# A change to a kernel

A Trainium2 kernel in Tile. Each change is traced through the code before it is run; then its result is given, and at the end why.

## The inputs

From the reference program:

~~~python
D_MODEL = 1024
BATCH = 1
SEQ = 256
DEPTH = 2
D_FF = 2816
FFN_RES_SCALE = 0.5
RMS_EPS = 1e-6
PLE_DIM = 256
QBLK = 128
A_HEADS = 8
A_KV_HEADS = 2
A_GROUP = A_HEADS // A_KV_HEADS
A_HEAD_DIM = 64
WINDOW = 128
B_HEADS = 8
B_Q_LORA = 256
B_KV_LORA = 128
B_NOPE_DIM = 64
B_ROPE_DIM = 32
B_V_DIM = 64
ROPE_THETA = 10000.0
C_HEADS = 16
C_HEAD_DIM = 64
FORGET_BIAS_CENTER = 3.0
N_EVEN = (DEPTH + 1) // 2
N_ODD = DEPTH // 2
EVEN_IN_SPLITS = (A_HEADS * A_HEAD_DIM, A_KV_HEADS * A_HEAD_DIM, A_KV_HEADS * A_HEAD_DIM, B_Q_LORA, B_KV_LORA, B_ROPE_DIM)
EVEN_IN_DIM = A_HEADS * A_HEAD_DIM + 2 * A_KV_HEADS * A_HEAD_DIM + B_Q_LORA + B_KV_LORA + B_ROPE_DIM
EVEN_MIX_DIM = A_HEADS * A_HEAD_DIM + B_HEADS * B_V_DIM
ODD_MIX_DIM = C_HEADS * C_HEAD_DIM
ODD_IN_DIM = 3 * ODD_MIX_DIM + C_HEADS
DEPTH_2 = 1
N_MEM = 256
EPS = 1e-6
NEG = -1e30
MOBA_HEADS = 8
MOBA_HD = 64
MOBA_WIDTH = MOBA_HEADS * MOBA_HD
MOBA_BLOCK = 256
MOBA_TOPK = 3
Q_CHUNK = 128
GMLP_GROUPS = 8
def setup_inputs(seed=0):
    out = dict(first_inputs(seed))
    for name, value in second_inputs(seed + 1).items():
        if name != "x":
            out[name + "_2"] = value
    return out
def setup_inputs(seed=0):
    import zlib
    import numpy as np
    out = dict(_drawn_inputs(seed))
    spreads = {}
    factors = {'ple_norm': 2.811,
     'ev_sinks': 3.7,
     'ev_cq_norm': 4.412,
     'ev_ckv_norm': 3.123,
     'norm_mix_g_2': 4.866,
     'gmlp_norm_g_2': 8.0,
     'norm_xa_g_2': 8.0,
     'norm_mem_g_2': 8.0,
     'norm_ffn_g_2': 30.88,
     'final_g_2': 31.968}
    for name, (base, spread) in spreads.items():
        noise = np.random.default_rng([zlib.crc32(name.encode()), seed]).standard_normal(out[name].shape)
        drawn = base * np.exp(spread * noise) if base else spread * noise
        out[name] = __import__('jax').numpy.asarray(drawn.astype(out[name].dtype))
    for name, factor in factors.items():
        out[name] = (out[name] * factor).astype(out[name].dtype)
    return out
~~~

## The kernel

This version passes the check below. Parts that the changes do not touch are left out, as marked.

~~~python
import numpy as np
import concourse.bass as bass
import concourse.tile as tile
from concourse import mybir
F = mybir.dt.float32
R = mybir.dt.float32r
I32 = mybir.dt.int32
U32 = mybir.dt.uint32
AF = mybir.ActivationFunctionType
OP = mybir.AluOpType
AX = mybir.AxisListType
D = 1024
S = 256
FF = 2816
NCH = FF // 256
EPS = 1e-6
NEG = -1e30
PIECE = 1024
NHL = 7
NRAW = 4
LAG = 5.2
# ... lines 22 to 28 stand in the diff
         "ffa_norm1", "mix_norm1", "ffb_norm1", "ple_norm1",
         "norm_mix_g_2", "norm_xa_g_2", "norm_mem_g_2", "norm_ffn_g_2"]
class Unit:
    __slots__ = ("blocks", "cost", "fn", "piece", "views")
    def __init__(self, fn, cost, blocks=()):
        self.fn, self.cost, self.blocks = fn, cost, list(blocks)
        self.piece = None
def cut(x, w):
    return x.rearrange("p (a b) -> p a b", b=w)
def gap(cost):
    return Unit(None, cost)
class Body:
    def __init__(self, tc, ap):
        self.tc, self.nc, self.ap = tc, tc.nc, ap
        self.ev, self.od, self.xa, self.m2, self.pe = {}, {}, {}, {}, {}
    def sb(self, shape, dt, tag, bufs=1):
        return self.pool.tile(shape, dt, name=tag, tag=tag, bufs=bufs)
    def slot(self, tag, bufs, n, dt=F):
        return self.sb([128, n], dt, tag, bufs)
    def short(self, dt=F):
        return self.slot("s", 10, 512, dt)
    def ps(self, shape, tag):
        bufs = 2 if tag[0] == "a" else 1
        full = self.psum.tile([128, 512], F, name=tag, tag=tag, bufs=bufs)
        n = int(np.prod(shape[1:]))
        v = full[:shape[0], :n]
        if len(shape) == 3:
            v = v.rearrange("p (a b) -> p a b", a=shape[1])
        elif len(shape) == 4:
            v = v.rearrange("p (a b c) -> p a b c", a=shape[1], b=shape[2])
        return v
    def mm3(self, out, xh, xl, wh, wl, start, stop):
        t = self.nc.tensor
        t.matmul(out, xh, wh, start=start, stop=False)
        t.matmul(out, xh, wl, start=False, stop=False)
        t.matmul(out, xl, wh, start=False, stop=stop)
    def lin(self, t, key, nk, cols, getx, tag, done, group=None):
        w = sum(c[1] for c in cols)
        per = group or max(1, PIECE // w)
        st = {}
        for k0 in range(0, nk, per):
            ks = list(range(k0, min(nk, k0 + per)))
            def fn(wv, ks=ks):
                if ks[0] == 0:
                    st["ps"] = self.ps([128, w], tag)
                for (wh, wl), k in zip(wv, ks):
                    xh, xl = getx(k)
                    self.mm3(st["ps"], xh, xl, wh, wl, k == 0, k == nk - 1)
                if ks[-1] == nk - 1:
                    done(st["ps"])
            yield Unit(fn, 3 * w * len(ks) / 2400.0, [(key, k, tuple(cols)) for k in ks])
    def lin2(self, t, key, nk, getx, tags, done, last_split=True):
        st = {}
        n = nk - 2 if last_split else nk
        for k in range(n):
            def fn(wv, k=k):
                if k == 0:
                    st[0], st[1] = self.ps([128, 512], tags[0]), self.ps([128, 512], tags[1])
                xh, xl = getx(k)
                for hf in range(2):
                    self.mm3(st[hf], xh, xl, wv[hf][0], wv[hf][1], k == 0, k == nk - 1)
                if k == nk - 1:
                    done(0, st[0])
                    done(1, st[1])
# ... lines 93 to 96 left out
            def fn(wv, hf=hf):
                if nk == 2:
                    st[hf] = self.ps([128, 512], tags[hf])
                for i, k in enumerate((nk - 2, nk - 1)):
                    xh, xl = getx(k)
                    self.mm3(st[hf], xh, xl, wv[i][0], wv[i][1], k == 0, k == nk - 1)
                done(hf, st[hf])
# ... lines 104 to 116 left out
    def split_T(self, src, n, dh, dl, tag, gain=None, scale=None):
# ... lines 118 to 121 left out
        if gain is None:
            if scale is None:
                nc.scalar.activation(dh, tp, AF.Copy)
                nc.vector.tensor_tensor(dl, tp, dh.bitcast(F), op=OP.subtract)
            else:
                nc.scalar.activation(dh, tp, AF.Copy, scale=scale)
                nc.vector.scalar_tensor_tensor(dl, tp, scale, dh.bitcast(F), op0=OP.mult, op1=OP.subtract)
        else:
            for j in range(n):
                nc.scalar.activation(dh[:, j, :], tp[:, j, :], AF.Copy, scale=gain[:, j:j + 1])
# ... lines 132 to 146 left out
            def fn(_):
                if hf == 0:
                    (newx or self.new_x)(t)
                s = self.h[t] if src is None else src(t)
                self.split_T(s[:, 512 * hf:512 * hf + 512], 4, self.xH[t][:, 4 * hf:4 * hf + 4, :],
                             self.xL[t][:, 4 * hf:4 * hf + 4, :], f"{'pm'[hf]}{t}",
                             gain=self.gcols[:, gi + 4 * hf:gi + 4 * hf + 4])
                if hf == 1:
                    ss = self.sumsq(s, 1024)
                    self.rs[t] = self.sb([128, 1], F, f"{rname}{t}", 2)
                    self.rsqrt(ss, 1024, self.rs[t])
# ... lines 158 to 162 left out
    def ffn(self, t, key, normname):
# ... lines 164 to 168 left out
        def gu(c):
# ... lines 170 to 175 left out
            return list(self.lin(t, key + "gu", 8, [(256 * c, 256), (FF + 256 * c, 256)], self.getx(t), f"m{t}", done))
# ... lines 177 to 183 left out
                def fn(wv, i=i):
                    if c == 0 and i == 0:
                        acc[0], acc[1] = self.ps([128, 512], f"a{t}"), self.ps([128, 512], f"a{t}")
                    if last and i == 0:
                        tr(c)
                    h, l = aT[c]
                    for j in range(2):
                        k, hf = (j, i) if last else (i, j)
                        self.mm3(acc[hf], h[:, k, :], l[:, k, :], wv[j][0], wv[j][1],
                                 c == 0 and k == 0, last and k == 1)
                    if last:
                        hs = self.h[t][:, 512 * i:512 * i + 512]
                        nc.vector.scalar_tensor_tensor(hs, acc[i], 0.5, hs, op0=OP.mult, op1=OP.add)
# ... lines 197 to 205 left out
                def fn(wv, f0=f0, c=c):
                    tr(c - 1)
                    f0(wv)
# ... lines 209 to 213 left out
    def ple(self, t, i):
        nc = self.nc
        pp = {}
        def load(_):
# ... lines 218 to 221 left out
            nc.scalar.activation(pp["H"], raw, AF.Copy)
# ... lines 223 to 226 left out
        ns = list(self.norm(t, f"ple_norm{i}"))
# ... lines 228 to 243 left out
    def attn(self, t, nh, nk, qk, v, hd, out, scale, mask=None, sink=None, cq=None, ptags=("p", "m")):
# ... lines 245 to 250 left out
            def fn(_):
                hb = G if nk == 1 else 2
                s = [cut(self.short(), 256) for _ in range(2)]
                sm = self.sb([128, 6, G], F, "sm", 4)
                mx, neg, den = sm[:, 0], sm[:, 1], sm[:, 2]
                for b in range(0, G, hb):
                    ps = self.ps([128, hb, K], f"a{t}")
                    for j in range(hb):
                        q, ks = qk(g * G + b + j)
                        for c, kk in enumerate(ks):
                            nc.tensor.matmul(ps[:, j, 128 * c:128 * c + 128], q, kk, start=True, stop=True)
                    for j in range(hb):
                        m, o, i = mask(g * G + b + j), s[(b + j) // 2][:, (b + j) % 2, :K], ps[:, j, :]
                        if m is None:
                            m = self.mask[:, :128].unsqueeze(1).to_broadcast([128, nk, 128])
                            o, i = cut(o, 128), cut(i, 128)
                        nc.vector.tensor_tensor_reduce(
                            out=o, in0=i, in1=m, op0=OP.add, op1=OP.max, scale=scale, scalar=-3e38,
                            accum_out=mx[:, b + j:b + j + 1])
                if sink is not None:
                    nc.vector.tensor_tensor(mx, mx, sink(g), op=OP.max)
                if cq is not None:
                    nc.vector.tensor_tensor(sm[:, 3], mx, cq(g), op=OP.add)
                    nc.vector.tensor_tensor(neg, cq(g), sm[:, 3], op=OP.subtract)
                else:
                    nc.vector.tensor_scalar(neg, mx, -1.0, None, op0=OP.mult)
                for j in range(G):
                    e = s[j // 2][:, j % 2, :K]
                    nc.scalar.activation(e, e, AF.Exp, bias=neg[:, j:j + 1], accum_out=den[:, j:j + 1])
                if sink is not None:
                    nc.gpsimd.tensor_tensor(sm[:, 3], sink(g), mx, op=OP.subtract)
                    nc.scalar.activation(sm[:, 4], sm[:, 3], AF.Exp)
                    nc.gpsimd.tensor_tensor(den, den, sm[:, 4], op=OP.add)
                nc.vector.reciprocal(sm[:, 5], den)
                st[g] = (s, sm)
            return Unit(fn, 1.7 if nk == 2 else 1.7)
        def trans(g):
            def fn(_):
                s, sm = st[g]
                hb = 4 // nk
                pT = []
                for i, b in enumerate(range(0, G, hb)):
                    tp = self.ps([128, hb, nk, 128], f"{ptags[i % len(ptags)]}{t}")
                    for j in range(hb):
                        for c in range(nk):
                            nc.tensor.transpose(tp[:, j, c, :], s[(b + j) // 2][:, (b + j) % 2, 128 * c:128 * c + 128],
                                                self.ident)
                    p = self.sb([128, 512], F, "pTs", 4).rearrange("p (a b c) -> p a b c", a=hb, b=nk)
                    if i % 2:
                        nc.vector.tensor_copy(p, tp)
                    else:
                        nc.scalar.activation(p, tp, AF.Copy)
                    pT.append(p)
                st[g] = (pT, sm)
            return Unit(fn, 1.0)
        def pv(g):
            def fn(_):
                pT, sm = st.pop(g)
                hb = 4 // nk
                po = self.ps([128, G, hd], f"{ptags[0]}{t}")
                for j in range(G):
                    vs = v(g * G + j)
                    for c in range(nk):
                        nc.tensor.matmul(po[:, j, :], pT[j // hb][:, j % hb, c, :], vs[c], start=c == 0, stop=c == nk - 1)
                nc.vector.tensor_tensor(out(g), po, sm[:, 5].unsqueeze(2).to_broadcast([128, G, hd]), op=OP.mult)
# ... lines 316 to 329 left out
        sb = cs[:, 1].unsqueeze(1).to_broadcast([128, nh, half])
# ... lines 331 to 335 left out
    def heads_T(self, src, w, n, dst, tag):
# ... lines 337 to 340 left out
        nc.scalar.activation(dst, tp[:w], AF.Copy)
# ... lines 342 to 346 left out
    def even(self, t):
        nc = self.nc
        yield from self.norm(t, "mix_norm0")
        V = self.ev.setdefault(t, {})
        def e0(ps):
            V["kt"] = self.slot("KT", 2, 2048)
# ... lines 353 to 364 left out
            nc.scalar.activation(V["e0"], ps, AF.Copy, scale=self.rs[t])
# ... lines 366 to 372 left out
        def e1(ps):
            nc.scalar.activation(V["ak"], ps[:, :128], AF.Copy, scale=self.rs[t])
            nc.scalar.activation(V["av"], ps[:, 128:], AF.Copy, scale=self.rs[t])
        def e2(ps):
            nc.scalar.activation(V["aq"], ps, AF.Copy, scale=self.rs[t])
# ... lines 378 to 383 left out
        us = list(self.lin(t, "ev_in", 8, [(672, 512)], self.getx(t), f"m{t}", e2))
# ... lines 385 to 391 left out
        def uq0(ps):
            nc.scalar.activation(V["qcat"][:, :, :64], ps.rearrange("p (h d) -> p h d", h=8), AF.Copy, scale=V["rq"])
        def uq1(ps):
            qr = V["qr"]
            nc.scalar.activation(qr, ps, AF.Copy, scale=V["rq"])
# ... lines 397 to 400 left out
        def kv(hf, ps):
            if hf == 0:
                nc.scalar.activation(V["kcat"][:, :, :64], ps.rearrange("p (h d) -> p h d", h=8), AF.Copy,
                                     scale=V["rkv"])
            else:
                nc.scalar.activation(V["v"], ps, AF.Copy, scale=V["rkv"])
# ... lines 407 to 412 left out
        a = list(self.attn(
# ... lines 414 to 417 left out
            def fn(_):
                if nm == "qcat":
                    V["qcatT", hf] = cut(self.short(), 128)
                    d = V["qcatT", hf]
                else:
                    d = V["kcatT"][:, 4 * hf:4 * hf + 4, :]
                self.heads_T(V[nm][:, 4 * hf:4 * hf + 4, :], 96, 4, d[:96], f"p{t}")
# ... lines 425 to 433 left out
            def fn(_):
                if hf == 0:
                    self.new_x(t)
                self.split_T(O()[:, 512 * hf:512 * hf + 512], 4, self.xH[t][:, 4 * hf:4 * hf + 4, :],
                             self.xL[t][:, 4 * hf:4 * hf + 4, :], f"m{t}")
            return Unit(fn, 0.5)
        b = list(self.attn(
# ... lines 441 to 456 left out
    def odd(self, t):
        nc = self.nc
        yield from self.norm(t, "mix_norm1")
        V = self.od.setdefault(t, {})
# ... lines 461 to 468 left out
        fu = list(self.lin(t, "od_in", 8, [(3072, 16)], self.getx(t), f"p{t}", fdone, group=8))
        yield from fu
        def cat(nm, hf, w):
            def done(ps):
# ... lines 473 to 476 left out
                nc.scalar.activation(V[nm][:, 8 * hf:8 * hf + 8, :64], ps.rearrange("p (h d) -> p h d", h=8), AF.Copy,
                                     scale=self.rs[t])
            return done
        def vdone(hf):
            def done(ps):
                if hf == 0:
                    V["v"] = self.slot("V", 2, 1024)
                nc.scalar.activation(V["v"][:, 512 * hf:512 * hf + 512], ps, AF.Copy, scale=self.rs[t])
# ... lines 485 to 495 left out
        def catT(nm, g):
            def fn(_):
                if nm == "q":
                    V["qT", g] = cut(self.slot("qT", 4, 512), 128)
                    d = V["qT", g]
                else:
                    if g == 0:
                        V["kT"] = cut(self.slot("KT", 2, 2048), 128)
                    d = V["kT"][:, 4 * g:4 * g + 4, :]
                self.heads_T(V[nm][:, 4 * g:4 * g + 4, :], 65, 4, d[:65], f"p{t}")
# ... lines 506 to 509 left out
        us = list(self.lin(t, "od_in", 8, [(0, 512)], self.getx(t), f"m{t}", cat("q", 0, 65)))
        us += list(self.lin(t, "od_in", 8, [(512, 512)], self.getx(t), f"m{t}", cat("q", 1, 65)))
# ... lines 512 to 515 left out
        us = list(self.lin(t, "od_in", 8, [(2048, 512)], self.getx(t), f"m{t}", vdone(0)))
        us += list(self.lin(t, "od_in", 8, [(2560, 512)], self.getx(t), f"m{t}", vdone(1)))
# ... lines 518 to 522 left out
        b = list(self.attn(
# ... lines 524 to 528 left out
            def fn(_):
                if hf == 0:
                    self.new_x(t)
                self.split_T(O()[:, 512 * hf:512 * hf + 512], 4, self.xH[t][:, 4 * hf:4 * hf + 4, :],
                             self.xL[t][:, 4 * hf:4 * hf + 4, :], f"m{t}")
# ... lines 534 to 545 left out
    def memkv(self, t):
        nc = self.nc
        V = self.xa.setdefault(t, {})
# ... lines 549 to 559 left out
            def fn(_):
                self.split_T(V["mem"][:, 512 * hf:512 * hf + 512], 4, *V["m"][hf], f"p{t}",
                             gain=self.gcols[:, gi + 4 * hf:gi + 4 * hf + 4])
            return fn
        def kdone(ps):
            V["kn"] = cut(self.sb([128, 512], F, "rope", 2), 128)
            nc.scalar.activation(V["kn"].rearrange("p a b -> p (a b)"), ps, AF.Copy, scale=V["rm"])
        def vdone(ps):
            nc.scalar.activation(V["v"], ps, AF.Copy, scale=V["rm"])
# ... lines 569 to 572 left out
        us = list(self.lin(t, "xa_kv", 8, [(512, 512)], x, f"m{t}", vdone))
        return ([Unit(load, 0.0)], [Unit(half(0), 0.5), Unit(half(1), 0.5)],
                list(self.lin(t, "xa_kv", 8, [(0, 512)], x, f"m{t}", kdone)), us[:1] + [Unit(kT, 0.5)] + us[1:])
    def fin1(self, t):
        nc = self.nc
        def fn(_):
            fin_g = self.slot("E", 2, 1024)
            self.row(fin_g, "final_norm", 1024)
            ss = self.sumsq(self.h[t], 1024)
            r = self.sb([128, 1], F, "rf", 2)
            self.rsqrt(ss, 1024, r)
            for hf in range(2):
                hs = self.h[t][:, 512 * hf:512 * hf + 512]
                nc.vector.scalar_tensor_tensor(hs, hs, r, fin_g[:, 512 * hf:512 * hf + 512], op0=OP.mult, op1=OP.mult)
        yield Unit(fn, 0.0)
    def mix2(self, t):
        nc = self.nc
        V = self.m2.setdefault(t, {})
        yield from self.norm(t, "norm_mix_g_2")
        x = self.getx(t)
        def qk(nm):
            def done(ps):
                if nm == "k":
                    V["c1"], V["c2"] = self.slot("C1", 2, 1040), self.slot("C2", 2, 1040)
                    V["kt"], V["vs"] = self.slot("KT", 2, 2048), self.slot("V", 2, 1024)
# ... lines 598 to 603 left out
                nc.scalar.activation(raw, ps, AF.Copy, scale=self.rs[t])
# ... lines 605 to 609 left out
            def fn(_):
                self.heads_T(V[nm].rearrange("p (n w) -> p n w", n=4), 128, 4, V[nm + "T"], f"p{t}")
            return Unit(fn, 0.5)
        def vdone(ps):
            nc.scalar.activation(V["v"], ps, AF.Copy, scale=self.rs[t])
# ... lines 615 to 632 left out
        a = list(self.attn(
# ... lines 634 to 636 left out
        gv = list(self.lin(t, "in2", 8, [(2048, 512)], x, f"m{t}", gelu("v_")))
# ... lines 638 to 664 left out
        for nm, c0 in (("ga", 2560), ("gb", 3584)):
            for hf in range(2):
                us += list(self.lin(t, "in2", 8, [(c0 + 512 * hf, 512)], x, f"m{t}", gate(nm, hf)))
# ... lines 668 to 684 left out
            def fn(_):
                if hf == 0:
                    self.new_x(t)
                self.split_T(V["ga"][:, 512 * hf:512 * hf + 512], 4, self.xH[t][:, 4 * hf:4 * hf + 4, :],
                             self.xL[t][:, 4 * hf:4 * hf + 4, :], f"{'pm'[hf]}{t}", scale=0.5)
# ... lines 690 to 694 left out
        us = list(self.lin2(t, "out2", 8, self.getx(t), (f"a{t}", f"a{t}"), self.residual(t)))
        yield us[0]
        yield from mload
        yield from us[1:5]
        yield from mT
        yield from us[5:]
        yield self.mark(t, "mix2")
        yield from self.cross(t, mk, mv)
    def cross(self, t, mk, mv):
        nc = self.nc
        V = self.xa[t]
        ns = list(self.norm(t, "norm_xa_g_2"))
        yield from mk
        yield from ns[1:3]
        yield from mv
        def qdone(ps):
            w = self.slot("E", 2, 1024)
            V["q"], V["qT"] = cut(w[:, :512], 128), cut(w[:, 512:], 128)
            nc.scalar.activation(V["q"].rearrange("p a b -> p (a b)"), ps, AF.Copy, scale=self.rs[t])
        yield from self.lin(t, "xa_q", 8, [(0, 512)], self.getx(t), f"m{t}", qdone)
        yield gap(0.7)
        def qT(_):
            self.heads_T(V["q"], 128, 4, V["qT"], f"p{t}")
        yield Unit(qT, 0.5)
        yield gap(0.7)
        O = self.sb_later(V, "out", [128, 1024], "ao", 2)
        a = list(self.attn(
            t, 4, 2, lambda h: (V["qT"][:, h, :], [self.xa[c]["kT"][:, h, :] for c in range(2)]),
            lambda h: [self.xa[c]["v"][:, 128 * h:128 * h + 128] for c in range(2)],
            128, lambda g: cut(O()[:, :512], 128), 128.0 ** -0.5, mask=lambda h: None))
        yield a[0]
        yield gap(3.0)
        yield a[1]
        yield gap(1.0)
        yield a[2]
        yield gap(1.0)
        def oT(_):
            self.new_x(t)
            self.split_T(O()[:, :512], 4, self.xH[t][:, :4], self.xL[t][:, :4], f"p{t}")
        yield Unit(oT, 0.5)
        yield gap(1.0)
        yield from self.lin2(t, "xa_o", 4, self.getx(t), (f"a{t}", f"a{t}"), self.residual(t))
    def units(self, t):
        for i in range(2):
            yield from self.ffn(t, f"ffa{i}", f"ffa_norm{i}")
            yield self.mark(t, f"ffa{i}")
            yield from (self.even(t) if i == 0 else self.odd(t))
            yield self.mark(t, f"mix{i}")
            yield from self.ffn(t, f"ffb{i}", f"ffb_norm{i}")
            if i == 0 and t == 1:
                yield Unit(self.stage2, 0.0)
            yield self.mark(t, f"ffb{i}")
            yield from self.ple(t, i)
            yield self.mark(t, f"ple{i}")
        yield from self.fin1(t)
        yield self.mark(t, "fin1")
        yield from self.mix2(t)
        yield self.mark(t, "xa")
# ... lines 753 to 760 stand in the diff
        pass
    def weights(self, units):
        self.pieces = []
        cur = 0
        for u in units[0]:
            if not u.blocks:
                continue
            w = sum(sum(c[1] for c in b[2]) for b in u.blocks)
            assert w <= PIECE
            if not self.pieces or cur + w > PIECE:
                self.pieces.append([])
                cur = 0
            u.piece = (len(self.pieces) - 1, cur)
            self.pieces[-1] += u.blocks
            cur += w
        it = iter([u for u in units[0] if u.blocks])
        for u in units[1]:
            if u.blocks:
                o = next(it)
                assert o.blocks == u.blocks
                u.piece = o.piece
        self.widths = [sum(sum(c[1] for c in b[2]) for b in p) for p in self.pieces]
        self.offs = np.concatenate([[0], np.cumsum([128 * w for w in self.widths])]).tolist()
        self.items = []
        for j in range(128 + DAHEAD):
            if j >= DAHEAD:
                self.items.append(("U", j - DAHEAD))
            if j < 128:
                self.items.append(("D", j))
        n = len(self.pieces)
        self.slots = [p % NHL for p in range(n)] + [m % NP for m in range(len(self.items))]
        last = {}
        self.prev = []
        for p, sl in enumerate(self.slots):
            self.prev.append(last.get(sl, -1))
            last[sl] = p
    def pack(self, get):
        out = np.empty(self.offs[-1], np.float32)
        for p, off, n in zip(self.pieces, self.offs, self.widths):
            v = out[off:off + 128 * n].reshape(128, n)
            c = 0
            for key, k, cols in p:
                for c0, w in cols:
                    v[:, c:c + w] = get(key)[128 * k:128 * k + 128, c0:c0 + w]
                    c += w
        return out
    def load_piece(self, p):
        n = len(self.pieces)
        if p < n:
            w, off = self.widths[p], self.offs[p]
            src = self.ap["ws"][off:off + 128 * w].rearrange("(p w) -> p w", w=w)
        else:
            w = PIECE
            kind, j = self.items[p - n]
            src = self.ap["wdn"][j] if kind == "D" else self.ap["wup"][:, j, :]
        raw = self.sb([128, PIECE], F, "raw", NRAW)[:, :w]
        self.nc.sync.dma_start(raw, src)
        self.raw[p] = raw
    def split(self, p):
        nc = self.nc
        while self.next_load < len(self.slots) and self.next_load < p + NRAW:
            self.load_piece(self.next_load)
            self.next_load += 1
        src = self.raw.pop(p)
        w = src.shape[-1]
        h, l = (self.slot(f"w{x}{self.slots[p]}", 1, PIECE, R)[:, :w] for x in "HL")
        nc.scalar.activation(h, src, AF.Copy)
        nc.vector.tensor_tensor(l, src, h.bitcast(F), op=OP.subtract)
        self.hl[p] = (h, l)
    def prefetch(self, upto, oldest):
        while self.next_split < len(self.slots) and self.next_split <= upto and self.prev[self.next_split] < oldest:
            self.split(self.next_split)
            self.next_split += 1
    def run_units(self, units):
        pos = [0, 0]
        clock = [0.0, 0.0]
        need = []
        for t in range(2):
            n, last = [0] * (len(units[t]) + 1), len(self.pieces)
            n[-1] = last
            for i in range(len(units[t]) - 1, -1, -1):
                if units[t][i].piece is not None:
                    last = units[t][i].piece[0]
                n[i] = last
            need.append(n)
        self.prefetch(AHEAD, 0)
        while pos[0] < len(units[0]) or pos[1] < len(units[1]):
# ... lines 848 to 854 stand in the diff
            u = units[t][pos[t]]
            if u.fn is not None:
                wv = []
                if u.piece is not None:
                    p, c = u.piece
                    self.prefetch(p, old)
                    assert p < self.next_split
                    h, l = self.hl[p]
                    for b in u.blocks:
                        w = sum(x[1] for x in b[2])
                        wv.append((h[:, c:c + w], l[:, c:c + w]))
                        c += w
# ... lines 867 to 873 stand in the diff
        gi = GAINS.index("norm_ffn_g_2") * 8
        def rs(_):
            ss = self.sumsq(self.h[t], 1024)
            V["r"] = self.sb([128, 1], F, "rf", 2)
            self.rsqrt(ss, 1024, V["r"])
            V["xn"] = [self.short() for _ in range(2)]
            for hf in range(2):
                nc.scalar.activation(V["xn"][hf], self.h[t][:, 512 * hf:512 * hf + 512], AF.Copy, scale=V["r"])
        def half(hf):
            def fn(_):
                k = slice(4 * hf, 4 * hf + 4)
                self.split_T(V["xn"][hf], 4, self.xH[t][:, k, :], self.xL[t][:, k, :],
                             f"{'pm'[hf]}{t}", gain=self.gcols[:, gi + 4 * hf:gi + 4 * hf + 4])
            return fn
        def qdone(c):
            def done(ps):
                V["q", c] = cut(self.slot("qT", 4, 512), 128)
                nc.scalar.activation(V["q", c], cut(ps, 128), AF.Copy)
            return done
        def qT(c):
            def fn(_):
                V["qT", c] = cut(self.slot("pTs", 4, 512), 128)
                self.heads_T(V.pop(("q", c)), 128, 4, V["qT", c], f"p{t}")
            return Unit(fn, 0.4)
        def best(c):
            def fn(_):
                if c == 0:
                    w = self.slot("C1", 2, 1040)
# ... lines 902 to 912 stand in the diff
        yield gap(4.5)
        yield Unit(half(0), 0.5)
        yield Unit(half(1), 0.5)
        yield gap(2.5)
        for c in range(4):
            us = list(self.lin(t, "peer_q", 8, [(512 * c, 512)], self.getx(t), f"m{t}", qdone(c)))
# ... lines 919 to 933 stand in the diff
        for j, x in enumerate(srcs):
            nc.vector.max(v[:, j, :8], x)
        for j, x in enumerate(srcs):
            nc.vector.match_replace(out=mr[:, j], in_to_replace=v[:, j, :8], in_values=x, imm_value=-3e38)
        for j, x in enumerate(srcs):
            nc.vector.max_index(iu[:, j, :8], v[:, j, :8], x)
        for j, x in enumerate(srcs):
            nc.vector.max(v[:, j, 8:], mr[:, j])
        for j, x in enumerate(srcs):
            nc.vector.max_index(iu[:, j, 8:], v[:, j, 8:], mr[:, j])
    def peer_sel(self, t):
        nc = self.nc
        V = self.pe[t]
        def cand(_):
            w = self.slot("C2", 2, 1040)
            V["c"] = cut(w[:, :8 * NC], NC)
            V["e"] = cut(w[:, 512:512 + 8 * NC], NC)
            v = V["v"].rearrange("p (h u) k -> p h u k", u=2)
            nc.vector.tensor_copy(V["if"], V["iu"])
            f = V["if"].rearrange("p (h u) k -> p h u k", u=2)
            nc.vector.tensor_scalar(f[:, :, 0, :], f[:, :, 0, :], 128.0, None, op0=OP.mult)
            o = 0
            for a in range(8):
                n = PAIRS[a]
                for eng, d, x in ((nc.vector, V["c"], v), (nc.gpsimd, V["e"], f)):
                    eng.tensor_tensor(d[:, :, o:o + n], x[:, :, 1, :n],
                                      x[:, :, 0, a:a + 1].to_broadcast([128, 8, n]), op=OP.add)
                o += n
            for eng, d, x in ((nc.vector, V["c"], v), (nc.gpsimd, V["e"], f)):
                eng.tensor_tensor(d[:, :, o:], x[:, :, 0, 8:], x[:, :, 1, 0:1].to_broadcast([128, 8, 8]), op=OP.add)
            w = self.slot("V", 2, 1024)
            names = ["tv", "tp", "tf", "ex", "es", "ei", "i1"]
            for i, nm in enumerate(names):
                V[nm] = w[:, 128 * i:128 * i + 128]
            V["sum"], V["rec"] = w[:, 896:904], w[:, 904:912]
        def top(hs):
            def fn(_):
                self.top16([V["c"][:, h, :] for h in hs], NC, cut(V["tv"], 16)[:, hs[0]:hs[-1] + 1],
                           cut(V["tp"], 16).bitcast(U32)[:, hs[0]:hs[-1] + 1])
            return fn
        def soft(_):
            tv, ex = cut(V["tv"], 16), cut(V["ex"], 16)
            nc.vector.tensor_copy(V["tf"], V["tp"].bitcast(U32))
            nc.vector.tensor_tensor(ex, tv, tv[:, :, 0:1].to_broadcast([128, 8, 16]), op=OP.subtract)
            nc.scalar.activation(V["ex"], V["ex"], AF.Exp)
            nc.vector.reduce_sum(V["sum"], ex, axis=AX.X)
            nc.vector.reciprocal(V["rec"], V["sum"])
            nc.vector.tensor_tensor(ex, ex, V["rec"].unsqueeze(2).to_broadcast([128, 8, 16]), op=OP.mult)
        def dec(h):
            def fn(_):
                eq = cut(self.slot("E", 2, 1024)[:, :16 * NC], NC)
                nc.vector.tensor_tensor(eq, self.iota[:, :NC].unsqueeze(1).to_broadcast([128, 16, NC]),
                                        cut(V["tf"], 16)[:, h, :].unsqueeze(2).to_broadcast([128, 16, NC]),
                                        op=OP.is_equal)
                nc.gpsimd.tensor_tensor(eq, eq, V["e"][:, h, :].unsqueeze(1).to_broadcast([128, 16, NC]), op=OP.mult)
                V["eq", h] = eq
            return fn
        def red(h):
            def fn(_):
                nc.vector.reduce_sum(cut(V["es"], 16)[:, h, :], V.pop(("eq", h)), axis=AX.X)
            return fn
        def fin(_):
            ei, i1 = V["ei"].bitcast(I32), V["i1"].bitcast(I32)
            nc.vector.tensor_copy(ei, V["es"])
            nc.vector.tensor_scalar(i1, ei, 7, None, op0=OP.logical_shift_right)
            nc.vector.tensor_scalar(ei, ei, 127, None, op0=OP.bitwise_and)
            nc.vector.tensor_copy(V["tf"], i1)
            nc.vector.tensor_copy(V["es"], ei)
            V["sl"] = cut(self.slot("rope", 2, 512), 128)
        def finT(_):
            ps = self.ps([128, 3, 128], f"p{t}")
# ... lines 1005 to 1010 stand in the diff
        yield Unit(soft, 1.0)
        for h in range(8):
            yield Unit(dec(h), 0.9)
            if h > 0:
                yield Unit(red(h - 1), 0.9)
        yield Unit(red(7), 0.9)
        yield Unit(fin, 0.8)
        yield gap(1.0)
        yield Unit(finT, 0.0)
    def peer_coef(self):
        nc = self.nc
        W = {}
        def hot(q):
            def fn(_):
                sl = self.pe[q // 32]["sl"]
                A, B = (cut(self.slot(n, 4, 512), 128) for n in ("pTs", "qT"))
                for i in range(4):
                    c = (4 * q + i) % 128
                    nc.gpsimd.tensor_scalar(A[:, i, :], self.iota, sl[:, 0, c:c + 1], None, op0=OP.is_equal)
                    nc.vector.tensor_scalar(B[:, i, :], self.iota, sl[:, 1, c:c + 1], sl[:, 2, c:c + 1],
                                            op0=OP.is_equal, op1=OP.mult)
                W[q] = A, B
            return fn
        def prod(q):
            def fn(_):
                A, B = W.pop(q)
                ps = self.ps([128, 4, 128], f"p{q % 2}")
                for i in range(4):
                    nc.tensor.matmul(ps[:, i, :], A[:, i, :], B[:, i, :], start=True, stop=True)
                if q % 4 == 0:
                    W["st"] = cut(self.slot("KT", 2, 2048), 16)
                o = 4 * (q % 4)
                nc.scalar.activation(W["st"][:, :, o:o + 4].rearrange("p i t -> p t i"), ps, AF.Copy)
                if q % 4 == 3:
                    nc.scalar.dma_start(self.coef[q // 4], W["st"])
            return fn
        for q in range(64 + 3):
            if q < 64:
                yield Unit(hot(q), 1.1)
            if q >= 3:
                yield Unit(prod(q - 3), 0.2)
    def load_coef(self, b):
        x = self.slot("KT", 2, 2048).rearrange("p (g i t) -> p g i t", g=16, i=8)
        self.nc.sync.dma_start(x, self.coef[:, :, 8 * b:8 * b + 8, :].rearrange("g p i t -> p g i t"))
        self.cb[b] = x
    def prep(self, j):
        nc = self.nc
        if j % 8 == 0:
            if j == 0:
                self.load_coef(0)
            if j + 8 < 128:
                self.load_coef(j // 8 + 1)
        ca = self.slot("qT", 4, 512)[:, :256]
        nc.gpsimd.tensor_tensor(cut(ca, 16), cut(self.act.pop(j), 16), self.cb[j // 8][:, :, j % 8, :],
                                op=OP.mult)
        w = self.slot("pTs", 4, 512, R)
        h, l = w[:, :256], w[:, 256:]
        nc.scalar.activation(h, ca, AF.Copy)
        nc.vector.tensor_tensor(l, ca, h.bitcast(F), op=OP.subtract)
        self.ca[j] = h, l
    def experts(self):
        nc = self.nc
        n0 = len(self.pieces)
        self.act, self.cb, self.ca = {}, {}, {}
        y = {}
        ring = [(f"w{x}{i}", 1, 1024) for i in range(NP, NHL) for x in "HL"] + [("s", 10, 512)] * 10 \
# ... lines 1077 to 1083 stand in the diff
                if j == 0:
                    for u in bg[at:]:
                        if u.fn is not None:
                            u.fn(None)
                    at = len(bg)
                    for i in range(2):
                        self.prep(i)
                    y = {(t, hf): self.ps([128, 512], f"a{t}") for t in range(2) for hf in range(2)}
                if j + 2 < 128:
                    self.prep(j + 2)
            self.prefetch(n0 + m, n0 + m)
            wh, wl = self.hl.pop(n0 + m)
            if kind == "D":
                if j % 2 == 0:
                    if not room:
                        tag, bufs, n = ring[nring % len(ring)]
                        w = cut(self.slot(tag, bufs, n)[:, :n // 512 * 512], 512)
                        room = [w[:, i] for i in range(n // 512)]
                        nring += 1
                    pair = room.pop(0)
                    self.act[j], self.act[j + 1] = pair[:, :256], pair[:, 256:]
                    ps = self.ps([128, 2, 256], f"m{j // 2 % 2}")
                for k in range(8):
                    c = slice(128 * k, 128 * k + 128)
                    xh, xl = (x[:, k].rearrange("p a b -> p (a b)") for x in (self.xjH, self.xjL))
                    nc.tensor.matmul(ps[:, j % 2, :], wh[:, c], xh, start=k == 0, stop=False)
                    nc.tensor.matmul(ps[:, j % 2, :], wh[:, c], xl, start=False, stop=False)
                    nc.tensor.matmul(ps[:, j % 2, :], wl[:, c], xh, start=False, stop=k == 7)
                if j % 2 == 1:
                    nc.scalar.activation(cut(pair, 256), ps, AF.Gelu_apprx_tanh)
            else:
                ch, cl = self.ca.pop(j)
                for t in range(2):
                    c = slice(128 * t, 128 * t + 128)
                    for hf in range(2):
                        d = slice(512 * hf, 512 * hf + 512)
                        self.mm3(y[t, hf], ch[:, c], cl[:, c], wh[:, d], wl[:, d], j == 0, j == 127)
            self.prefetch(n0 + m + AHEAD, n0 + m + 1)
            while at < len(bg) and clock < BG * (m + 1):
                if bg[at].fn is not None:
                    bg[at].fn(None)
                clock += bg[at].cost
                at += 1
        g = self.slot("ao", 2, 1024)
        self.row(g, "final_g_2", 1024)
        for t in range(2):
            for hf in range(2):
                hs = self.h[t][:, 512 * hf:512 * hf + 512]
                nc.vector.tensor_tensor(hs, y[t, hf], hs, op=OP.add)
            self.on_mark(t, "peer")
            ss = self.sumsq(self.h[t], 1024)
            r = self.sb([128, 1], F, "rf", 2)
            self.rsqrt(ss, 1024, r)
            for hf in range(2):
                c = slice(512 * hf, 512 * hf + 512)
                hs = self.h[t][:, c]
                nc.vector.scalar_tensor_tensor(hs, hs, r, g[:, c], op0=OP.mult, op1=OP.mult)
                nc.sync.dma_start(self.ap["out"][128 * t:128 * t + 128, c], hs)
# ... lines 1142 to 1191 left out
        self.raw, self.hl, self.next_load, self.next_split = {}, {}, 0, 0
        with tc.tile_pool(name="sb", bufs=1) as self.pool, \
                tc.tile_pool(name="ps", bufs=1, space=bass.MemoryType.PSUM) as self.psum, \
# ... lines 1195 to 1265 left out
def kernel(**inputs):
# ... lines 1267 to 1270 left out
    with tile.TileContext(nc) as tc:
        ap = {}
        body = Body(tc, ap)
        units = [list(body.units(t)) for t in range(2)]
# ... lines 1275 to 1283 left out
~~~

## The check

Each version is built for the chip and then run in the instruction-level simulator with its race detector on. The run must end, and the outputs must be finite and agree with the reference within bounds. A version can fail by a data race, a semaphore race, a deadlock, NaN or inf, wrong values, a read of memory that it has not written, or a refusal by the build. The simulator fills memory that was never written with NaN and refuses most reads of bytes that still belong to an earlier tile. Tile gives a tile its slot at its first write; tiles of one tag take their slots in the order in which the code first writes them, while other ready work may be reordered; a deadlock over slots is found when the kernel is built.

## Change 1, to the kernel above

~~~diff
--- before.py
+++ after.py
@@ -22,7 +22,7 @@
 AHEAD = 2
 NP = 3
 DAHEAD = 88
-BG = 1.3
+BG = 1.7
 PAIRS = [16 // (a + 1) for a in range(16)]
 NC = sum(PAIRS)
 GAINS = ["ffa_norm0", "mix_norm0", "ffb_norm0", "ple_norm0",
@@ -753,8 +753,6 @@
         if t == 1:
             yield Unit(self.stage3, 0.0)
         yield from self.peer_q(t)
-        if t == 0:
-            yield from self.peer_sel(t)
     def mark(self, t, name):
         return Unit(lambda _: self.on_mark(t, name), 0.0)
     def on_mark(self, t, name):
@@ -848,7 +846,7 @@
             t = 0
             if pos[0] >= len(units[0]) or (clock[0] - clock[1] >= LAG and pos[1] < len(units[1])):
                 t = 1
-            old = need[1][pos[1]]
+            old = min(need[0][pos[0]], need[1][pos[1]])
             u0 = units[0][pos[0]] if pos[0] < len(units[0]) else None
             if t == 0 and u0.piece is not None and u0.piece[0] >= self.next_split and self.prev[u0.piece[0]] >= old:
                 t = 1
@@ -867,7 +865,7 @@
                 u.fn(wv)
             clock[t] += u.cost
             pos[t] += 1
-            self.prefetch(need[0][pos[0]] + AHEAD, need[1][pos[1]])
+            self.prefetch(need[0][pos[0]] + AHEAD, min(need[0][pos[0]], need[1][pos[1]]))
     def peer_q(self, t):
         nc = self.nc
         V = self.pe.setdefault(t, {})
@@ -902,11 +900,12 @@
                     V["v"] = cut(w[:, :256], 16)
                     V["iu"] = cut(w[:, 256:512], 16).bitcast(U32)
                     V["if"] = cut(w[:, 512:768], 16)
+                    V["s"] = cut(self.slot("KT", 2, 2048), 128)
                 ps = self.ps([128, 4, 128], f"a{t}")
                 q = V.pop(("qT", c))
                 for j in range(4):
                     nc.tensor.matmul(ps[:, j, :], q[:, j, :], self.subT[:, 4 * c + j, :], start=True, stop=True)
-                self.top16([ps[:, j, :] for j in range(4)], 128, V["v"][:, 4 * c:4 * c + 4], V["iu"][:, 4 * c:4 * c + 4])
+                nc.scalar.activation(V["s"][:, 4 * c:4 * c + 4], ps, AF.Copy)
             return Unit(fn, 1.0)
         yield gap(1.2)
         yield Unit(rs, 0.0)
@@ -919,15 +918,25 @@
             yield us[0]
             if c > 0:
                 yield qT(c - 1)
+            if t == 0 and c > 1:
+                yield self.pick(t, c - 2, 0, 0.0)
             yield us[1]
             yield us[2]
             if c > 0:
                 yield best(c - 1)
+            if t == 0 and c > 1:
+                yield self.pick(t, c - 2, 1, 0.0)
             yield us[3]
         yield gap(0.7)
         yield qT(3)
         yield gap(0.7)
         yield best(3)
+    def pick(self, t, c, i, cost=2.1):
+        def fn(_):
+            V = self.pe[t]
+            k = slice(4 * c + 2 * i, 4 * c + 2 * i + 2)
+            self.top16([V["s"][:, j, :] for j in range(k.start, k.stop)], 128, V["v"][:, k], V["iu"][:, k])
+        return Unit(fn, cost)
     def top16(self, srcs, n, v, iu):
         nc = self.nc
         mr = cut(self.slot("junk", 1, 512), 128)[:, :, :n]
@@ -1005,6 +1014,9 @@
             for j, nm in enumerate(("tf", "es", "ex")):
                 nc.tensor.transpose(ps[:, j, :], V[nm], self.ident)
             nc.scalar.activation(V["sl"][:, :3, :], ps, AF.Copy)
+        for c in range(2 if t == 0 else 0, 4):
+            yield self.pick(t, c, 0)
+            yield self.pick(t, c, 1)
         yield Unit(cand, 2.0)
         for i in range(0, 8, 4):
             yield Unit(top(list(range(i, i + 4))), 2.4)
@@ -1077,7 +1089,7 @@
             + [("ao", 2, 1024)] * 2 + [("E", 2, 1024)] * 2 + [("V", 2, 1024)] * 2 + [("C1", 2, 1040)] * 2 \
             + [("C2", 2, 1040)] * 2
         room, nring = [], 0
-        bg = list(self.peer_sel(1)) + list(self.peer_coef())
+        bg = list(self.peer_sel(0)) + list(self.peer_sel(1)) + list(self.peer_coef())
         clock, at = 0.0, 0
         for m, (kind, j) in enumerate(self.items):
             if kind == "U":
~~~

### Trace

1. Hunks in order.
 - `BG` goes from 1.3 to 1.7: more background cost per expert item.
 - `units` loses `peer_sel(0)` at the tail of token tile 0.
 - `run_units` passes `min(need[0][..], need[1][..])` as the oldest needed piece, in two places. It touches the `wH*`/`wL*` tags.
 - `best(c)` takes a `KT` slot as `V["s"]`, cut to [128,16,128], and copies PSUM `a{t}` into it on ScalarE instead of running `top16` on PSUM.
 - `peer_q` yields `pick(t, c-2, 0/1, 0.0)` for t=0 and c>1.
 - `pick` is new: `top16` over two rows of `V["s"]` into `V["v"]`, `V["iu"]` (tag `C1`), using `junk`.
 - `peer_sel` first yields the remaining picks.
 - `bg` now starts with `peer_sel(0)`.

2. Are all 16 score rows picked, each after its write? For t=0, at c=2 `best(0)` has already run (it is yielded at c=1), and picks (0,0), (0,1) follow. At c=3, `best(1)` ran at c=2, and picks (1,0), (1,1) follow. `for c in range(2 if t == 0 else 0, 4)` then covers c=2 and 3. For t=1 it covers 0 to 3. Rows run from `4*c+2*i`: 0,1; 2,3; up to 14,15. Every row of `V["v"]` and `V["iu"]` is therefore written before `nc.vector.tensor_copy(V["if"], V["iu"])` in `cand`.

3. Operands of the new calls. `V["s"][:, 4c:4c+4]` is [128,4,128] float32, matching `ps`. ScalarE may read PSUM and write SBUF. Inside `pick`, `x` is [128,128] in SBUF and `v` is [128,2,16]. `mr` is [128,4,128], of which `mr[:, 0]` and `mr[:, 1]` are written by `match_replace` and then read by `max` and `max_index`. No unwritten part of `junk` is read. 2048 floats divided by 128 gives the 16 rows needed, and no tag grows. The copy is float32 to float32 with no scale, so selected values and positions should not move.

4. Does `KT` (two slots) hold a tile that is needed later? `mix2` takes one per tile through `V["kt"]`, and `cross` for t=1 reads `self.xa[0]["kT"]`, whose allocation is in left-out lines and may sit there. The worst case is that t=0's `best(0)` displaces something that t=1's `cross` still has to read.
 Clock of t=0 from the start of `peer_q`, X: gaps and halves give 1.2+4.5+0.5+0.5+2.5 = 9.2. Each 512-wide `lin` has four units of 3*512*2/2400 = 1.28, so c=0 adds 5.12. At c=1, three units plus `qT(0)` add 4.24. `best(0)` stands near X+18.5.
 The rule `clock[0] - clock[1] >= LAG` keeps t=1 within about 5.2 plus one unit, hence near X+12 or later. Up to the tail, the costs of both tiles are equal, the stage units being 0.0. So t=1 has passed all of `cross`, and `stage3`, in code order. Every earlier `KT` reader precedes the new first write.

5. The next `KT` users. `V["s"]` of t=0 and t=1 hold both slots until the last picks. The next allocation is `W["st"]` in `prod(3*0)`, yielded by `peer_coef`, which follows both `peer_sel` lists in `bg`. `load_coef` comes later still, through `prep(0)` after the flush. All readers of `V["s"]` come first, so no slot cycle arises.

6. `C1` changes its first writer. The tile is created in `best(0)` but is now first written in a pick. For t=0 that is pick (0,0) in the unit loop; for t=1 it is in `bg`. Order of first writes is t=0, then t=1, with two slots. The `mix2` holders were read before. In the experts the ring asks for `C1` later; its position is tested next.

7. Ring against the longer background. Ring pairs: eight `w` tiles of two give 16 (w3 to w6, H and L), ten `s` give 26, `ao` 26–29, `E` 30–33, `V` 34–37, `C1` 38–41, `C2` 42–45. One pair is taken per two D items, and items 0 to 87 are all D. `E` is thus first requested at m=60, `V` at 68, `C1` at 76, `C2` at 84.
 Background cost: `peer_sel(0)` is 4*2.1 + 2 + 2*2.4 + 1 + 16*0.9 + 0.8 + 1 = 32.4; `peer_sel(1)` adds 8.4, giving 40.8. Sum 73.2. Since `clock < BG * (m + 1)` is driven up after each item, both lists are issued by m of about 43 (1.7*43 = 73.1, so 43 or 44). Does an act tile take a slot still to be read by `dec`, `red` or `fin`? 44 is below 60, so all of those reads precede.
 `bg` continues with 64*(1.1+0.2) = 83.2, total 156.4 against 1.7*88 = 149.6. The remainder is run by `for u in bg[at:]` at U item 0, before `prep(0)`, and takes slots only of `pTs`, `qT`, `KT` and PSUM `p*`, none of which is in the printed ring.

8. Two `peer_sel` runs in sequence. `C2`, `V` and `rope` have two slots, one per t. `E` holds `eq` of h and h-1 only, and `red(7)` of t=0 precedes `dec(0)` of t=1. Both `sl` tiles stay live on `rope` until `hot`; no printed `rope` request falls between. `hot(q)` reads `self.pe[q // 32]["sl"]`, and both `finT` units precede it.

9. PSUM. `best` still uses `a{t}`, now freed by ScalarE's copy. `finT` uses `p{t}`, D items use `m0`/`m1`, and `y` takes all four `a` slots only after the flush. Tile orders accesses to a shared bank between engines, and two live tiles never share one.

10. Does `min` in `run_units` trip `assert p < self.next_split`? t=1 is chosen early only when `prev[p] >= old`, that is, while it lags. With t=0 ahead, need[0] is at least need[1] and the minimum equals the old value. Once t=0 has finished, `n[-1] = last` gives `need[0]` equal to the piece count, so the minimum is again need[1]. `prev[p]` is below p, so a due piece can always be split. The removed `peer_sel` units carried no piece.

11. `self.pe[0]` exists when `peer_sel(0)` starts: `peer_q(0)` set it when the unit lists were built, and its fields are filled by the run. Per-t names (`V["tv"]`, `V["es"]`) do not mix between tiles.

12. Weighing. The riskiest new access is `V["s"]` on the two `KT` slots, held into the expert phase; it closes because `list(self.peer_coef())` stands after both `peer_sel` lists. Ring reuse of `E` and `V` closes by 44 against 60. What remains is the left-out `xa` `kT` allocation, bounded by the lag count. The forecast is a pass.

Verdict before the run: it passes the check (chance of passing: 88 in 100).

### Result

The version passed the check.

## Why change 1 passed

A near version deadlocked:

~~~text
DeadlockException: Deadlock detected!
Tile wH1_11607 (needed by I-11609, InstActivation from kernel.py::825) is waiting for a slot of tag 'wH1' (without tag= or offset=, a tile's tag is its name) of pool 'sb' (bufs=1); all of that tag's slots are held by wH1_11525.
Tile raw_11649 (needed by I-11650, InstDMACopy from kernel.py::815) is waiting for a slot of tag 'raw' (without tag= or offset=, a tile's tag is its name) of pool 'sb' (bufs=4); all of that tag's slots are held by raw_11502, raw_11523, raw_11579, raw_11605.
If the tiles on a line above must be live at the same time, raise bufs= for their tag or give some of them another tag.
[cut]
~~~

From that version to this one:

~~~diff
--- before.py
+++ after.py
@@ -847,5 +847,5 @@
             if pos[0] >= len(units[0]) or (clock[0] - clock[1] >= LAG and pos[1] < len(units[1])):
                 t = 1
-            old = need[1][pos[1]]
+            old = min(need[0][pos[0]], need[1][pos[1]])
             u0 = units[0][pos[0]] if pos[0] < len(units[0]) else None
             if t == 0 and u0.piece is not None and u0.piece[0] >= self.next_split and self.prev[u0.piece[0]] >= old:
@@ -866,5 +866,5 @@
             clock[t] += u.cost
             pos[t] += 1
-            self.prefetch(need[0][pos[0]] + AHEAD, need[1][pos[1]])
+            self.prefetch(need[0][pos[0]] + AHEAD, min(need[0][pos[0]], need[1][pos[1]]))
     def peer_q(self, t):
         nc = self.nc
@@ -920,5 +920,5 @@
                 yield qT(c - 1)
             if t == 0 and c > 1:
-                yield self.pick(t, c - 2, 0)
+                yield self.pick(t, c - 2, 0, 0.0)
             yield us[1]
             yield us[2]
@@ -926,5 +926,5 @@
                 yield best(c - 1)
             if t == 0 and c > 1:
-                yield self.pick(t, c - 2, 1)
+                yield self.pick(t, c - 2, 1, 0.0)
             yield us[3]
         yield gap(0.7)
@@ -932,10 +932,10 @@
         yield gap(0.7)
         yield best(3)
-    def pick(self, t, c, i):
+    def pick(self, t, c, i, cost=2.1):
         def fn(_):
             V = self.pe[t]
             k = slice(4 * c + 2 * i, 4 * c + 2 * i + 2)
             self.top16([V["s"][:, j, :] for j in range(k.start, k.stop)], 128, V["v"][:, k], V["iu"][:, k])
-        return Unit(fn, 2.1)
+        return Unit(fn, cost)
     def top16(self, srcs, n, v, iu):
         nc = self.nc
~~~

The weak place is weight-slot reuse while the two token tiles sit at different pieces. `prefetch` issues a split into a slot once `self.prev[self.next_split] < oldest`. The near version took `oldest` from `need[1]` alone, which is sound only while tile 1 is behind.

Its four `pick` units cost 2.1 each and run only for t == 0, adding 8.4 to `clock[0]` against `LAG = 5.2`. Tile 1 can therefore overtake tile 0. Ordinary pieces reuse a slot seven pieces later, but the first expert items use `m % NP`, so their predecessor may be among the last pieces. The new `wH1` tile is then written ahead of tile 0's still-unissued reads of the old one. The message shows this form: `wH1_11607` waits for `wH1_11525`, and behind it all four `raw` slots are held. That these are an expert item and a last `peer_q` piece is likely, since the message does not say.

Here `yield self.pick(t, c - 2, 0, 0.0)` keeps the clocks comparable, and `min(need[0][pos[0]], need[1][pos[1]])` withholds the slot until both tiles have passed. Which of the two would suffice alone was not run. The rule comes from the code and the message. The `KT` and ring orders close as the trace counted.

On a chip. No chip run of this version is shown, and a pass in the simulator leaves that open.

The trace in hindsight. Step 10 met the deciding lines but treated `min` as a harmless restatement; it never asked what happens when tile 1 leads, nor why the picks cost 0.0. So the pass was reached without the main risk.

Step 10 is false in "t=1 is chosen early only when `prev[p] >= old`": `clock[0] - clock[1] >= LAG` also chooses it. Also false there: "prev[p] is below p, so a due piece can always be split". The test is `prev < oldest`, and `oldest` may be the other tile's smaller need.

The counts in steps 4 and 7 hold: 18.56, 32.4, 40.8, 156.4 against 149.6. Step 4 leaned on left-out lines for the `kT` allocation; the pass settles that doubt for this build.

To carry over. When work of one of two interleaved streams is re-costed or moved, check whether the other stream can now overtake it, and that a shared weight slot is released by the slower of the two, above all where the slot cycle changes from `NHL` to `NP`.
